# Interleaving row-tiled matmuls across two PSUM banks in the RWKV-7 chunk stages, with one product moved to another bank tag

A Trainium2 kernel in Tile, reviewed for correctness before it was run.

## The reference

~~~python
import math
import jax, jax.numpy as jnp
from jax import lax
import numpy as np
D_MODEL = 1024
BATCH = 1
SEQ = 1024
DEPTH = 2
N_AB_LAYERS = (DEPTH + 1) // 2
N_C_LAYERS = DEPTH // 2
RG_WIDTH = D_MODEL
RG_BLOCKS = 8
RG_BLOCK_DIM = RG_WIDTH // RG_BLOCKS
RG_CONV = 4
RG_C = 8.0
HG_WIDTH = D_MODEL
HG_HEAD_DIM = 128
HG_HEADS = HG_WIDTH // HG_HEAD_DIM
HG_CHUNK = 64
AB_IN_WIDTH = 2 * RG_WIDTH + 4 * HG_WIDTH
AB_MIX_WIDTH = RG_WIDTH + HG_WIDTH
AB_SPLITS = [RG_WIDTH, 2 * RG_WIDTH, 2 * RG_WIDTH + HG_WIDTH,
             2 * RG_WIDTH + 2 * HG_WIDTH, 2 * RG_WIDTH + 3 * HG_WIDTH]
RW_WIDTH = 2 * D_MODEL
RW_HEAD_DIM = 64
RW_HEADS = RW_WIDTH // RW_HEAD_DIM
RW_LORA = 64
RMS_EPS = 1e-6
GN_EPS = 64e-5
kernel_name = "hybrid_rglru_hgrn2_rwkv7_trunk"
def rms_norm(x, g):
    x32 = x.astype(jnp.float32)
    y = x32 * lax.rsqrt(jnp.mean(x32 * x32, axis=-1, keepdims=True) + RMS_EPS)
    return (y * g.astype(jnp.float32)).astype(x.dtype)
def causal_depthwise_conv(x, w, b):
    c = x.shape[-1]
    y = lax.conv_general_dilated(
        x, w.astype(x.dtype)[:, None, :], window_strides=(1,),
        padding=[(RG_CONV - 1, 0)], dimension_numbers=("NWC", "WIO", "NWC"),
        feature_group_count=c)
    return y + b.astype(x.dtype)
def rg_lru(x, w_a, b_a, w_x, b_x, lam):
    bsz, s, _ = x.shape
    xb = x.reshape(bsz, s, RG_BLOCKS, RG_BLOCK_DIM)
    gate_r = jax.nn.sigmoid(jnp.einsum("bsnc,ncd->bsnd", xb, w_a).reshape(bsz, s, RG_WIDTH) + b_a)
    gate_i = jax.nn.sigmoid(jnp.einsum("bsnc,ncd->bsnd", xb, w_x).reshape(bsz, s, RG_WIDTH) + b_x)
    log_a = -RG_C * gate_r * jax.nn.softplus(-lam)
    a = jnp.exp(log_a)
    mult = jnp.sqrt(-jnp.expm1(2.0 * log_a))
    u = mult * (gate_i * x)
    def combine(left, right):
        return (left[0] * right[0], right[0] * left[1] + right[1])
    _, h = lax.associative_scan(combine, (a, u), axis=1)
    return h
def hgrn2_mix(q, f_pre, v, lb):
    bsz, s, _ = q.shape
    n = s // HG_CHUNK
    log_f = jnp.log(lb + (1.0 - lb) * jax.nn.sigmoid(f_pre))
    k = (1.0 - lb) * jax.nn.sigmoid(-f_pre)
    def to_chunks(t):
        return t.reshape(bsz, n, HG_CHUNK, HG_HEADS, HG_HEAD_DIM).transpose(0, 3, 1, 2, 4)
    q, k, v, log_f = to_chunks(q), to_chunks(k), to_chunks(v), to_chunks(log_f)
    cum = jnp.cumsum(log_f, axis=3)
    total = cum[:, :, :, -1:, :]
    q_dec = q * jnp.exp(cum)
    k_inv = k * jnp.exp(-cum)
    k_end = k * jnp.exp(total - cum)
    causal = jnp.tril(jnp.ones((HG_CHUNK, HG_CHUNK), dtype=bool))
    scores = jnp.where(causal, jnp.einsum("bhnld,bhnmd->bhnlm", q_dec, k_inv), 0.0)
    o_intra = jnp.einsum("bhnlm,bhnme->bhnle", scores, v)
    def step(state, inp):
        q_c, k_c, v_c, dec_c = inp
        o_c = jnp.einsum("bhld,bhde->bhle", q_c, state)
        state = state * dec_c[..., None] + jnp.einsum("bhld,bhle->bhde", k_c, v_c)
        return state, o_c
    xs = (jnp.moveaxis(q_dec, 2, 0), jnp.moveaxis(k_end, 2, 0), jnp.moveaxis(v, 2, 0),
          jnp.moveaxis(jnp.exp(total[:, :, :, 0, :]), 2, 0))
    state0 = jnp.zeros((bsz, HG_HEADS, HG_HEAD_DIM, HG_HEAD_DIM), jnp.float32)
    _, o_inter = lax.scan(step, state0, xs)
    o = o_intra + jnp.moveaxis(o_inter, 0, 2)
    return o.transpose(0, 2, 3, 1, 4).reshape(bsz, s, HG_HEADS, HG_HEAD_DIM)
def rglru_hgrn2_layer(h, norm_g, w_in, conv_w, conv_b, w_a, b_a, w_x, b_x, lam, lb, hg_g, w_out):
    bsz, s, _ = h.shape
    u = rms_norm(h, norm_g).astype(jnp.float32)
    z = u @ w_in
    xa, ga, q, f_pre, iv, gb = jnp.split(z, AB_SPLITS, axis=-1)
    xa = causal_depthwise_conv(xa, conv_w, conv_b)
    ya = rg_lru(xa, w_a, b_a, w_x, b_x, lam) * jax.nn.silu(ga)
    o = hgrn2_mix(q, f_pre, iv, lb)
    o = o * lax.rsqrt(jnp.mean(o * o, axis=-1, keepdims=True) + RMS_EPS) * hg_g
    yb = o.reshape(bsz, s, HG_WIDTH) * jax.nn.silu(gb)
    out = jnp.concatenate([ya, yb], axis=-1) @ w_out
    return h + out.astype(h.dtype)
def rwkv7_scan(r, decay, k, v, kk, a):
    bsz = r.shape[0]
    def step(state, inp):
        r_t, w_t, k_t, v_t, kk_t, a_t = inp
        s_kk = jnp.einsum("bhvk,bhk->bhv", state, kk_t)
        state = (state * w_t[:, :, None, :]
                 - s_kk[..., None] * (kk_t * a_t)[:, :, None, :]
                 + v_t[..., None] * k_t[:, :, None, :])
        y_t = jnp.einsum("bhvk,bhk->bhv", state, r_t)
        return state, y_t
    xs = tuple(jnp.moveaxis(t, 1, 0) for t in (r, decay, k, v, kk, a))
    state0 = jnp.zeros((bsz, RW_HEADS, RW_HEAD_DIM, RW_HEAD_DIM), jnp.float32)
    _, y = lax.scan(step, state0, xs)
    return jnp.moveaxis(y, 0, 1)
def rwkv7_layer(h, norm_g, mu, w_r, w_k, w_v, w_g, w0, w1, w2, a0, a1, a2,
                k_k, k_a, r_k, lnx_g, lnx_b, w_o):
    bsz, s, _ = h.shape
    u = rms_norm(h, norm_g).astype(jnp.float32)
    delta = jnp.pad(u, ((0, 0), (1, 0), (0, 0)))[:, :-1] - u
    mu = mu.astype(jnp.float32)
    x_r, x_w, x_k, x_v, x_a, x_g = (u + delta * mu[i] for i in range(6))
    def heads(t):
        return t.reshape(bsz, s, RW_HEADS, RW_HEAD_DIM)
    r = x_r @ w_r
    k_raw = x_k @ w_k
    v = x_v @ w_v
    gate = jax.nn.silu(x_g @ w_g)
    w_log = -jax.nn.softplus(-(w0 + jnp.tanh(x_w @ w1) @ w2)) - 0.5
    decay = jnp.exp(-jnp.exp(w_log))
    a = jax.nn.sigmoid(a0 + (x_a @ a1) @ a2)
    kk = heads(k_raw * k_k)
    kk = kk / jnp.maximum(jnp.sqrt(jnp.sum(kk * kk, axis=-1, keepdims=True)), 1e-12)
    k = heads(k_raw * (1.0 + (a - 1.0) * k_a))
    r, v, decay, a = heads(r), heads(v), heads(decay), heads(a)
    y = rwkv7_scan(r, decay, k, v, kk, a)
    mean = jnp.mean(y, axis=-1, keepdims=True)
    var = jnp.mean(jnp.square(y - mean), axis=-1, keepdims=True)
    y = ((y - mean) * lax.rsqrt(var + GN_EPS)).reshape(bsz, s, RW_WIDTH) * lnx_g + lnx_b
    bonus = (jnp.sum(r * k * r_k, axis=-1, keepdims=True) * v).reshape(bsz, s, RW_WIDTH)
    out = ((y + bonus) * gate) @ w_o
    return h + out.astype(h.dtype)
def setup_inputs(seed: int = 0) -> dict:
    key = jax.random.key(seed)
    ks = iter(jax.random.split(key, 40))
    f32 = jnp.float32
    def nrm(shape, scale):
        return jax.random.normal(next(ks), shape, f32) * scale
    x = nrm((BATCH, SEQ, D_MODEL), 1.0)
    ab_norm_g = 1.0 + nrm((N_AB_LAYERS, D_MODEL), 0.02)
    ab_w_in = nrm((N_AB_LAYERS, D_MODEL, AB_IN_WIDTH), D_MODEL ** -0.5)
    rg_conv_w = nrm((N_AB_LAYERS, RG_CONV, RG_WIDTH), RG_CONV ** -0.5)
    rg_conv_b = nrm((N_AB_LAYERS, RG_WIDTH), 0.02)
    rg_w_a = nrm((N_AB_LAYERS, RG_BLOCKS, RG_BLOCK_DIM, RG_BLOCK_DIM), RG_BLOCK_DIM ** -0.5)
    rg_b_a = nrm((N_AB_LAYERS, RG_WIDTH), 0.02)
    rg_w_x = nrm((N_AB_LAYERS, RG_BLOCKS, RG_BLOCK_DIM, RG_BLOCK_DIM), RG_BLOCK_DIM ** -0.5)
    rg_b_x = nrm((N_AB_LAYERS, RG_WIDTH), 0.02)
    a_pow = jax.random.uniform(next(ks), (N_AB_LAYERS, RG_WIDTH), f32, minval=0.9, maxval=0.999)
    p = a_pow ** (1.0 / RG_C)
    rg_lambda = jnp.log(p) - jnp.log1p(-p)
    hg_lb_logits = nrm((N_AB_LAYERS + 1, HG_WIDTH), 0.1)
    hg_norm_g = 1.0 + nrm((N_AB_LAYERS, HG_HEAD_DIM), 0.02)
    ab_w_out = nrm((N_AB_LAYERS, AB_MIX_WIDTH, D_MODEL), AB_MIX_WIDTH ** -0.5)
    c_norm_g = 1.0 + nrm((N_C_LAYERS, D_MODEL), 0.02)
    c_mu = jax.random.uniform(next(ks), (N_C_LAYERS, 6, D_MODEL), f32)
    c_w_r = nrm((N_C_LAYERS, D_MODEL, RW_WIDTH), D_MODEL ** -0.5)
    c_w_k = nrm((N_C_LAYERS, D_MODEL, RW_WIDTH), D_MODEL ** -0.5)
    c_w_v = nrm((N_C_LAYERS, D_MODEL, RW_WIDTH), D_MODEL ** -0.5)
    c_w_g = nrm((N_C_LAYERS, D_MODEL, RW_WIDTH), D_MODEL ** -0.5)
    c_w0 = jnp.linspace(-6.0, -1.0, RW_WIDTH, dtype=f32)[None, :] + nrm((N_C_LAYERS, RW_WIDTH), 0.1)
    c_w1 = nrm((N_C_LAYERS, D_MODEL, RW_LORA), D_MODEL ** -0.5)
    c_w2 = nrm((N_C_LAYERS, RW_LORA, RW_WIDTH), 0.5 * RW_LORA ** -0.5)
    c_a0 = nrm((N_C_LAYERS, RW_WIDTH), 0.1)
    c_a1 = nrm((N_C_LAYERS, D_MODEL, RW_LORA), D_MODEL ** -0.5)
    c_a2 = nrm((N_C_LAYERS, RW_LORA, RW_WIDTH), RW_LORA ** -0.5)
    c_k_k = 0.85 + nrm((N_C_LAYERS, RW_WIDTH), 0.02)
    c_k_a = 1.0 + nrm((N_C_LAYERS, RW_WIDTH), 0.02)
    c_r_k = nrm((N_C_LAYERS, RW_HEADS, RW_HEAD_DIM), 0.1)
    c_lnx_g = 1.0 + nrm((N_C_LAYERS, RW_WIDTH), 0.02)
    c_lnx_b = nrm((N_C_LAYERS, RW_WIDTH), 0.02)
    c_w_o = nrm((N_C_LAYERS, RW_WIDTH, D_MODEL), RW_WIDTH ** -0.5)
    final_g = 1.0 + nrm((D_MODEL,), 0.02)
    return {
        "x": x, "ab_norm_g": ab_norm_g, "ab_w_in": ab_w_in, "rg_conv_w": rg_conv_w,
        "rg_conv_b": rg_conv_b, "rg_w_a": rg_w_a, "rg_b_a": rg_b_a, "rg_w_x": rg_w_x,
        "rg_b_x": rg_b_x, "rg_lambda": rg_lambda, "hg_lb_logits": hg_lb_logits,
        "hg_norm_g": hg_norm_g, "ab_w_out": ab_w_out, "c_norm_g": c_norm_g, "c_mu": c_mu,
        "c_w_r": c_w_r, "c_w_k": c_w_k, "c_w_v": c_w_v, "c_w_g": c_w_g, "c_w0": c_w0,
        "c_w1": c_w1, "c_w2": c_w2, "c_a0": c_a0, "c_a1": c_a1, "c_a2": c_a2,
        "c_k_k": c_k_k, "c_k_a": c_k_a, "c_r_k": c_r_k, "c_lnx_g": c_lnx_g,
        "c_lnx_b": c_lnx_b, "c_w_o": c_w_o, "final_g": final_g,
    }
def reference(x, ab_norm_g, ab_w_in, rg_conv_w, rg_conv_b, rg_w_a, rg_b_a, rg_w_x, rg_b_x,
              rg_lambda, hg_lb_logits, hg_norm_g, ab_w_out, c_norm_g, c_mu, c_w_r, c_w_k,
              c_w_v, c_w_g, c_w0, c_w1, c_w2, c_a0, c_a1, c_a2, c_k_k, c_k_a, c_r_k,
              c_lnx_g, c_lnx_b, c_w_o, final_g):
    lb_table = jnp.cumsum(jax.nn.softmax(hg_lb_logits.astype(jnp.float32), axis=0), axis=0)
    h = x
    for layer in range(DEPTH):
        j = layer // 2
        if layer % 2 == 0:
            h = rglru_hgrn2_layer(h, ab_norm_g[j], ab_w_in[j], rg_conv_w[j], rg_conv_b[j],
                                  rg_w_a[j], rg_b_a[j], rg_w_x[j], rg_b_x[j], rg_lambda[j],
                                  lb_table[j], hg_norm_g[j], ab_w_out[j])
        else:
            h = rwkv7_layer(h, c_norm_g[j], c_mu[j], c_w_r[j], c_w_k[j], c_w_v[j], c_w_g[j],
                            c_w0[j], c_w1[j], c_w2[j], c_a0[j], c_a1[j], c_a2[j], c_k_k[j],
                            c_k_a[j], c_r_k[j], c_lnx_g[j], c_lnx_b[j], c_w_o[j])
    return rms_norm(h, final_g)
_first_inputs = setup_inputs
def setup_inputs(seed=0):
    import zlib
    import numpy as np
    out = dict(_first_inputs(seed))
    spreads = {}
    factors = {'rg_b_a': 53.199,
     'rg_b_x': 39.221,
     'hg_norm_g': 5.592,
     'c_norm_g': 3.232,
     'c_w1': 3.719,
     'c_w2': 3.681,
     'c_a0': 3.614,
     'c_k_k': 64.0,
     'c_k_a': 6.612,
     'c_lnx_g': 56.592,
     'c_lnx_b': 59.12,
     'final_g': 8.416}
    for name, (base, spread) in spreads.items():
        noise = np.random.default_rng([zlib.crc32(name.encode()), seed]).standard_normal(out[name].shape)
        drawn = base * np.exp(spread * noise) if base else spread * noise
        out[name] = __import__('jax').numpy.asarray(drawn.astype(out[name].dtype))
    for name, factor in factors.items():
        out[name] = (out[name] * factor).astype(out[name].dtype)
    return out
_narrow_inputs = setup_inputs
def setup_inputs(seed=0):
    out = dict(_narrow_inputs(seed))
    wider = {'c_k_k': 6.76, 'c_lnx_g': 3.96, 'c_lnx_b': 3.95, 'final_g': 3.26}
    for name, times in wider.items():
        mean = out[name].mean()
        out[name] = (mean + times * (out[name] - mean)).astype(out[name].dtype)
    return out
_drawn_inputs = setup_inputs
def setup_inputs(seed=0):
    import zlib
    import numpy as np
    out = dict(_drawn_inputs(seed))
    spreads = {}
    factors = {}
    for name, (base, spread) in spreads.items():
        noise = np.random.default_rng([zlib.crc32(name.encode()), seed]).standard_normal(out[name].shape)
        drawn = base * np.exp(spread * noise) if base else spread * noise
        out[name] = __import__('jax').numpy.asarray(drawn.astype(out[name].dtype))
    for name, factor in factors.items():
        out[name] = (out[name] * factor).astype(out[name].dtype)
    return out
~~~

## The kernel before

This version passed the check below.

Parts that the change does not touch are left out, as marked.

~~~python
import math
from contextlib import ExitStack
import concourse.bass as bass
import concourse.tile as tile
from concourse import mybir
from concourse.masks import make_identity
from concourse._compat import with_exitstack
F32 = mybir.dt.float32
F32R = mybir.dt.float32r
BF16 = mybir.dt.bfloat16
U32 = mybir.dt.uint32
AF = mybir.ActivationFunctionType
ALU = mybir.AluOpType
AX = mybir.AxisListType
PSUM = bass.MemoryType.PSUM
DRAM = bass.MemoryType.DRAM
P = 128
T = 1024
D = 1024
TH = 512
TQ = 256
NK = D // P
NCH = TH // 64
NPAIR = 16
KAPPA = math.exp(-0.5)
@with_exitstack
def trunk_kernel(ctx: ExitStack, tc: tile.TileContext, I, out, dbg=None):
    nc = tc.nc
    V, S, G, PE = nc.vector, nc.scalar, nc.gpsimd, nc.tensor
    mult, add, sub = ALU.mult, ALU.add, ALU.subtract
    cp = ctx.enter_context(tc.tile_pool(name="cp", bufs=1))
    cg = ExitStack()
    c0 = cg.enter_context(tc.tile_pool(name="c0", bufs=1, side="right"))
    big = ctx.enter_context(tc.tile_pool(name="big", bufs=1))
    ps0 = ExitStack()
    wp = [ps0.enter_context(tc.tile_pool(name="wp", bufs=1))]
    nw = [dict(wst=4, w=2)]
    pp = [ps0.enter_context(tc.tile_pool(name="pp", bufs=1, space=PSUM))]
    nb_ = [dict(g=3, m=2, q=2, e=1)]
    dp = ctx.enter_context(tc.tile_pool(name="dp", bufs=1, space=DRAM))
    def bank(tag):
        return lambda name: pp[0].tile([P, 512], F32, tag=tag, bufs=nb_[0][tag], name=name)
    pg, pm, pe_, pq_, pb_, ps_, ph_, py_ = (bank(t) for t in "gmeqbshy")
    def after(later, earlier):
        tc.add_manual_dep(later.ins, earlier.ins.name,
# ... lines 46 to 49 left out
    pre = pres.enter_context(tc.tile_pool(name="pre", bufs=1, side="right"))
    xts = []
    for tb in range(8):
        xt = pre.tile([P, D], F32, tag="xt", bufs=8, name=f"xt{tb}")
# ... lines 54 to 57 left out
    tp = setup.enter_context(tc.tile_pool(name="tp", bufs=1))
    ident = cp.tile([P, P], F32, name="ident")
    make_identity(nc, ident)
    onesr = c0.tile([P, P], F32R, name="onesr")
    bd = cp.tile([P, P], F32, name="bd")
    triu = c0.tile([P, P], F32, name="triu")
    rwm = cp.tile([P, P], F32, name="rwm")
    cols = cp.tile([P, 3], F32, name="cols")
# ... lines 66 to 71 left out
    strict = tp.tile([P, P], F32, name="strict")
# ... lines 73 to 79 left out
    tmpc = tp.tile([P, P], F32, name="tmpc")
# ... lines 81 to 84 left out
    cent = cp.tile([P, P], F32, name="cent")
    V.scalar_tensor_tensor(cent, tmpc, -1.0 / 64, ident, op0=mult, op1=add)
    eye = cp.tile([P, 8, 32], F32, name="eye")
# ... lines 88 to 98 left out
    def params(gi, queue):
        grp = groups[gi]
        n = sum(r for _, r in grp)
        rows = tp.tile([P, P], F32, name=f"rows{gi}")
# ... lines 103 to 116 left out
        pt = cp.tile([P, P], F32, name=f"prm{gi}")
# ... lines 118 to 125 left out
    y0d = [[dp.tile([4, P, TH], F32, name=f"y0d{hf}{g}") for g in range(4)] for hf in range(2)]
    h1d = dp.tile([T, D], F32, name="h1d")
    u1d = [dp.tile([P, NK, TH], F32, name=f"u1d{hf}") for hf in range(2)]
    gd = dp.tile([4, 8, P, 2, TQ], F32, name="gd")
    y1d = [[dp.tile([4, P, TH], F32, name=f"y1d{hf}{g}") for g in range(4)] for hf in range(2)]
    cd = dp.tile([4, 8, P, 2, TQ], F32, name="cd")
    ad = dp.tile([4, 8, P, 2, TQ], F32, name="ad")
    lact = None
    def load_w(src, k, c, name):
# ... lines 135 to 137 left out
        for q in range(2):
            ks = slice(q * k2, (q + 1) * k2)
            st = wp[0].tile([P, k2, c], F32, tag="wst", bufs=nw[0]["wst"], name=f"wst_{name}")
# ... lines 141 to 145 left out
    def wsplit(st, k2, c, name, pool=False):
        h = wp[0].tile([P, k2, c], F32R, tag="wH", bufs=nw[0]["w"], name=f"wH_{name}")
        l = wp[0].tile([P, k2, c], F32R, tag="wL", bufs=nw[0]["w"], name=f"wL_{name}")
# ... lines 149 to 151 left out
    def xtile(i, w, name):
        return big.tile([P, TH], F32R, tag="xHxL"[2 * w:2 * w + 2] + "2" * (i >= 12), bufs=4 if i >= 12 else 12,
# ... lines 154 to 162 left out
    def rms_rstd(pool, ss, n, width, name):
        v = pool.tile([P, n], F32, tag="rs_v", bufs=2, name=f"rsv_{name}")
        r = pool.tile([P, n], F32, tag="rs_r", bufs=2, name=f"rsr_{name}")
        t = pool.tile([P, n], F32, tag="rs_t", bufs=2, name=f"rst_{name}")
# ... lines 167 to 221 left out
    for hf in range(2):
        ss = pre.tile([P, 4], F32, tag="ss", bufs=2, name=f"ss{hf}")
        xh4 = xts[hf * 4:hf * 4 + 4]
        for tb in range(4):
            jk = pre.tile([P, D], BF16, tag="jk", bufs=2, name="jk")
# ... lines 227 to 245 left out
    small = c0.tile([P, 12, 8], F32, name="small")
# ... lines 247 to 274 left out
    kam1 = cp.tile([P, 16], F32, name="kam1")
# ... lines 276 to 279 left out
    r0 = es.enter_context(tc.tile_pool(name="r0", bufs=1, side="right"))
    hts = [r0.tile([P, 4, D], F32, name="ht0")]
    l0 = ctx.enter_context(ExitStack())
    w0 = l0.enter_context(tc.tile_pool(name="w0", bufs=1))
    def W0(tag, name=None, bufs=1, shape=(P, TH), dtype=F32):
        return w0.tile(list(shape), dtype, tag=tag, bufs=bufs, name=name or tag)
# ... lines 286 to 502 left out
    l0.close()
    hr = (slice(0, 64), slice(64, 128))
    ur = (slice(64, 128), slice(0, 64))
    lor = []
    def shifted(new, t0, n, k):
# ... lines 508 to 525 left out
    lo = lop.enter_context(tc.tile_pool(name="lo", bufs=1))
    def lonew(use, shape):
        return lo.tile(list(shape), F32, tag=use, bufs=dict(u=2, dl=1, xm=2)[use], name=use)
    ws = []
    def lora_w():
        for w1 in ("c_w1", "c_a1"):
            hs, ls = [], []
            v = I[w1][0].rearrange("(k p) c -> p k c", p=P)
            for q in range(2):
                st = wp[0].tile([P, 4, P], F32, tag="wst", bufs=nw[0]["wst"], name="l1st")
                for d in range(2):
                    (nc.sync if d else nc.scalar).dma_start(st[:, :, d * 64:(d + 1) * 64], v[:, q * 4:q * 4 + 4])
                h = lo.tile([P, 4, P], F32R, name=f"{w1}h{q}")
                l = lo.tile([P, 4, P], F32R, name=f"{w1}l{q}")
# ... lines 540 to 544 left out
    def lora(hf):
        pss = [pq_("lora"), (pq_ if nb_[0]["q"] > 1 else pe_)("lora")]
        for k in range(NK):
            u, dl = shifted(lonew, hf * TH, TH, k)
            for j, i in ((0, 1), (1, 4)):
                xh = lo.tile([P, TH], F32R, tag="lxh", bufs=2, name="lxh")
                xl = lo.tile([P, TH], F32R, tag="lxl", bufs=2, name="lxl")
# ... lines 552 to 556 left out
        fl = lo.tile([P, TH], F32R, name=f"lorl{hf}")
        fs = []
        for j, act in ((0, AF.Tanh), (1, AF.Copy)):
            f = lo.tile([P, TH], F32, tag="lf", bufs=2, name="lf")
            S.activation(f, pss[j], act)
            fh = lo.tile([P, TH], F32R, name=f"lorh{hf}{j}")
            S.copy(fh, f)
            V.tensor_tensor(fl[hr[j]], f[hr[j]], fh[hr[j]].bitcast(F32), op=sub)
            fs.append(fh)
        lor.append((fs, fl))
    e0 = es.enter_context(tc.tile_pool(name="e0", bufs=1))
    hts.append(e0.tile([P, 4, D], F32, name="ht1"))
    op0 = []
    for hf in range(2):
# ... lines 571 to 576 left out
        op0.append(out_proj(hf, y0d, I["ab_w_out"][0], ((0, 2), (1, 3)) if hf == 0 else ((0, 2, 1, 3),),
                            lambda: r0.tile([P, 2, TH], F32, tag="yst", bufs=2, name="yst"), start0,
                            lambda i: pg(f"acc{i}"), fin0))
    def norm1(hf):
        ht = hts[hf]
        ss = e0.tile([P, 4], F32, tag="ss", bufs=2, name=f"ss1{hf}")
        for tb in range(4):
            t0 = hf * TH + tb * P
            nc.sync.dma_start(h1d[t0:t0 + P, :], ht[:, tb, :])
            jk = e0.tile([P, D], BF16, tag="jk", bufs=1, name="jk")
            S.activation(jk, ht[:, tb, :], AF.Square, accum_out=ss[:, tb:tb + 1])
        rstd = rms_rstd(e0, ss, 4, D, f"h{hf}")
        for tb in range(4):
            V.tensor_scalar(ht[:, tb, :], ht[:, tb, :], rstd[:, tb:tb + 1], None, op0=mult)
        for k in range(NK):
            ps = pm("hT")
            for tb in range(4):
                PE.transpose(ps[:, tb * P:(tb + 1) * P], ht[:, tb, k * P:(k + 1) * P], ident)
            uk = e0.tile([P, TH], F32, tag="uk", bufs=3, name="uk")
            S.activation(uk, ps, AF.Copy, scale=prm["c_norm_g"][:, k:k + 1])
            nc.sync.dma_start(u1d[hf][:, k, :], uk)
    xg = {}
    def mix_g(hf):
        xh, xl = xtiles("g", hf)
        for k in range(NK):
            u, dl = shifted(lonew, hf * TH, TH, k)
            mix(lonew("xm", (P, TH)), u, dl, 5, k, xh[k], xl[k])
        xg[hf] = xh, xl
    sigs = []
    def put(d, hf, p, o):
        nc.scalar.dma_start(d[2 * hf:2 * hf + 2, p // 2, :, p % 2].rearrange("q p t -> p q t"),
                            o.rearrange("p (q t) -> p q t", t=TQ))
    def gate(hf, p):
        w = load_w(I["c_w_g"][0][:, p * P:(p + 1) * P], NK, P, "g")
        ps = pg("gr")
        gemm(ps, w, *xg[hf])
        o = lo.tile([P, TH], F32, tag="gro", bufs=3, name="gro")
        sigs.append(S.activation(o, ps, AF.Sigmoid))
        V.tensor_tensor(o, ps, o, op=mult)
        put(gd, hf, p, o)
    run(op0[0])
    run(op0[1], 1)
    norm1(0)
    run(op0[1], 1)
    lora_w()
    lora(0)
    run(op0[1])
    mix_g(0)
    norm1(1)
    pre = 6
    for p in range(pre):
        gate(0, p)
    lora(1)
    es.close()
    gr = lop.enter_context(tc.tile_pool(name="gr", bufs=1))
    sm64 = gr.tile([P, TH], F32, name="sm64")
    G.memset(sm64, 1.0)
    G.memset(sm64.rearrange("p (c t) -> p c t", t=64)[:, :, 0:1], 0.0)
    def second(j, p, w):
        cs = slice((p % 4) * P, (p % 4 + 1) * P)
        if p % 4 == 0:
            st = wp[0].tile([P, 512], F32, tag="wst", bufs=nw[0]["wst"], name="l2st")
            for d in range(2):
                nc.sync.dma_start(st[d * 64:(d + 1) * 64, :], I[("c_w2", "c_a2")[j]][0][:, p * P:p * P + 512])
            hl = gr.tile([P, 512], F32R, tag="l2hl", bufs=3, name="l2hl")
            S.copy(hl, st)
            h2 = gr.tile([P, 512], F32R, tag="l2h2", bufs=3, name="l2h2")
            V.tensor_copy(h2[0:64], hl[0:64].bitcast(F32))
            V.tensor_tensor(h2[64:128], st[64:128], hl[64:128].bitcast(F32), op=sub)
            w[:] = [hl, h2]
        hl, h2 = w
        for hf in range(2):
            ps = pq_("lora2")
            PE.matmul(ps, h2[:, cs], lor[hf][0][j], start=True, stop=False)
            PE.matmul(ps, hl[hr[j], cs], lor[hf][1][hr[j]], start=False, stop=True)
            o = gr.tile([P, TH], F32, tag="sec", bufs=3, name="sec")
            act = S.activation(o, ps, AF.Sigmoid, bias=prm["c_w0" if j == 0 else "c_a0"][:, p:p + 1])
            if j == 0:
                o2 = gr.tile([P, TH], F32, tag="cum", bufs=2, name="cum")
                V.tensor_tensor_scan(o2, sm64, o, 0.0, op0=mult, op1=add)
                put(cd, hf, p, o2)
            else:
                put(ad, hf, p, o)
        return act
    l2w = [], []
    for p in range(pre, NPAIR):
        sigs.append(second(0, p - pre, l2w[0]))
        gate(0, p)
    mix_g(1)
    left = [(0, p) for p in range(NPAIR - pre, NPAIR)] + [(1, p) for p in range(NPAIR)]
    for p in range(NPAIR):
        for _ in range(-(-len(left) // (NPAIR - p))):
            j, q = left.pop(0)
            sigs.append(second(j, q, l2w[j]))
        gate(1, p)
    xkv = {}
    def stage_x(qt, new):
        xs = [[[] for w in "hl"] for nm in "krv"]
        for js in ((0, 1), (2,)) if qt == 0 else ((0, 1, 2),):
            for j in js:
                for k in range(0, NK, 2):
                    for w in range(2):
                        x = xtile(0, w, "x").rearrange("p (j t) -> p j t", t=TQ)
                        xs[j][w] += [x[:, 0], x[:, 1]]
            for k in range(NK):
                u, dl = shifted(new, qt * TQ, TQ, k)
                for j in js:
                    mix(new("xm", (P, TQ)), u, dl, (2, 0, 3)[j], k, xs[j][0][k], xs[j][1][k])
        xkv[qt] = xs
    stage_x(0, lonew)
    lop.close()
    cg.close()
    ps0.close()
    u1 = ctx.enter_context(ExitStack())
    pp[0] = u1.enter_context(tc.tile_pool(name="pp1", bufs=1, space=PSUM))
    wp[0] = u1.enter_context(tc.tile_pool(name="wp1", bufs=1))
    nw[0] = dict(wst=4, w=3)
    w1p = u1.enter_context(tc.tile_pool(name="w1", bufs=1))
    def W1(tag, bufs=1, shape=(P, TH), dtype=F32, name=None):
        return w1p.tile(list(shape), dtype, tag=tag, bufs=bufs, name=name or tag)
    def ch(t, w=64):
        return t.rearrange("p (c t) -> p c t", t=w)
    def eo(t):
        return t.rearrange("p (g e t) -> p g e t", e=2, t=64)
    pcnt = dict(g=2, m=2, b=1, s=1, h=1, y=1)
    pmap = {u_: t for t, us in dict(
        g="g",
        m="pn pb pa pat pbt",
        b="pvt pr0 pl pl2",
        s="pvr p1 p2",
        h="ph",
        y="py",
    ).items() for u_ in us.split()}
    def pu(use):
        return pp[0].tile([P, 512], F32, tag=pmap[use], bufs=pcnt[pmap[use]], name=use)
    xb = W1("xb", shape=(P, 8, P))
    G.memset(xb, 0.0)
    gen = [None]
    bdr = W1("bdr", shape=(P, P), dtype=F32R)
    V.tensor_copy(bdr, bd)
    def headsum(x, use):
        ps = pu(use)
        PE.matmul(ps, bd, x, start=True, stop=True)
        return ps
    def headsum2(x, use):
        ps = pu(use)
        h, l = W1("sqa", dtype=F32R), W1("hsl", dtype=F32R)
        S.copy(h, x)
        G.tensor_tensor(l, x, h.bitcast(F32), op=sub)
        PE.matmul(ps, bdr, h, start=True, stop=False)
        PE.matmul(ps, bdr, l, start=False, stop=True)
        return ps
    def fill(n=1):
        for _ in range(n):
            if gen[0] is not None and next(gen[0], True) is True:
                gen[0] = None
    def spare(w, name):
        return big.tile([P, TH], F32, tag=("xH2", "xL2")[w], bufs=4, name=name)
    sper = W1("sper", shape=(P, NPAIR, 64))
    id2 = W1("id2", shape=(P, 64))
    for h in range(2):
        V.tensor_copy(id2[hr[h]], ident[hr[h], hr[h]])
    def xnew(use, shape):
        tag = dict(u="P", dl="uv", xm="xm")[use]
        return W1(tag, bufs=dict(P=4, uv=4, xm=3)[tag], shape=shape, name=use)
    tabs = S.preload_act_table_set("natural_log_exp_and_others")
    for i in sigs:
        after(tabs, i)
    order_w = [(nm, W, p_ * TQ, q) for _ in range(4) for p_ in range(8)
               for nm, W in (("kr", I["c_w_k"][0]), ("r", I["c_w_r"][0]), ("v", I["c_w_v"][0])) for q in range(4)]
    loaded, parts = [], []
    def piece(i):
        while len(loaded) < min(i + 4, len(order_w)):
            nm, W, c0, q = order_w[len(loaded)]
            st = wp[0].tile([P, 2, TQ], F32, tag="wst", bufs=nw[0]["wst"], name=f"w_{nm}")
            nc.sync.dma_start(st, W[:, c0:c0 + TQ].rearrange("(k p) c -> p k c", p=P)[:, q * 2:q * 2 + 2])
            loaded.append(st)
        while len(parts) < min(i + 2, len(order_w)):
            j = len(parts)
            parts.append(wsplit(loaded[j], 2, TQ, order_w[j][0], j > 0))
        return parts[i]
    def stage_g(u):
        for j, (x, nm) in enumerate(zip(xkv[u["qt"]], ("kr", "r", "v"))):
            ps = pu("g")
            for k in range(NK):
                wh, wl = piece(((u["qt"] * 8 + u["pp"]) * 3 + j) * 4 + k // 2)
                for i in range(2):
                    cs = slice(i * P, (i + 1) * P)
                    o = ps[:, i * TQ:(i + 1) * TQ]
                    h, l = wh[:, k % 2, cs], wl[:, k % 2, cs]
                    PE.matmul(o, h, x[0][k], start=(k == 0 and i == 0), stop=False, skip_group_check=True)
                    PE.matmul(o, h, x[1][k], start=False, stop=False, skip_group_check=True)
                    PE.matmul(o, l, x[0][k], start=False, stop=(k == NK - 1), skip_group_check=True)
                if k < NK - 1:
                    yield
            u[nm] = W1(nm, bufs=3) if nm == "v" else spare(0, nm)
            S.copy(u[nm], ps)
            yield
    def halves(tag, bufs, shape):
        return [W1(tag, bufs=bufs, shape=shape) for _ in range(2)]
    def two(pp_):
        return [(slice(i * TQ, (i + 1) * TQ), slice(2 * pp_ + i, 2 * pp_ + i + 1)) for i in range(2)]
    def stage_a(u):
        qt, pp_ = u["qt"], u["pp"]
        kr = u["kr"]
        vb = u["v"]
        rt = u["r"]
        cum = W1("cum", bufs=2)
        nc.scalar.dma_start(cum, cd[qt, pp_].rearrange("p i t -> p (i t)"))
        a = spare(1, "a")
        nc.scalar.dma_start(a, ad[qt, pp_].rearrange("p i t -> p (i t)"))
        lamt = W1("lam", bufs=1, shape=(P, NCH, 65))
        G.memset(lamt[:, :, 0:1], 1.0)
        after(S.activation(lamt[:, :, 1:65], ch(cum), AF.Exp, scale=-KAPPA), tabs)
        lc = W1("lc", bufs=6, shape=(P, NCH))
        G.tensor_scalar(lc, lamt[:, :, 64], 1.0, None, op0=mult)
        li = cum
        S.activation(li, cum, AF.Exp, scale=KAPPA)
        k = spare(1, "k")
        for h_, c1 in two(pp_):
            S.activation(k[:, h_], a[:, h_], AF.Identity, scale=prm["c_k_a"][:, c1], bias=kam1[:, c1])
        V.tensor_tensor(k, kr, k, op=mult)
        sq = W1("sqa", bufs=1)
        for h_, c1 in two(pp_):
            S.activation(sq[:, h_], kr[:, h_], AF.Square, scale=prm["c_k_k"][:, c1])
        pn = headsum(sq, "pn")
        V.tensor_scalar(sq, pn, 1e-24, None, op0=ALU.max)
        fill()
        S.activation(sq, sq, AF.Ln)
        S.activation(sq, sq, AF.Exp, scale=-0.5)
        kk = kr
        for h_, c1 in two(pp_):
            V.scalar_tensor_tensor(kk[:, h_], kr[:, h_], prm["c_k_k"][:, c1], sq[:, h_], op0=mult, op1=mult)
        pt = W1("P", bufs=4, shape=(P, 16, 64))
        bk = W1("BK", bufs=1, shape=(P, NCH, P))
        lam2 = lamt.rearrange("p (g e) t -> p g e t", e=2)
        for e in range(2):
            V.scalar_tensor_tensor(pt[:, 1 - e:8:2], eo(kk)[:, :, e], -1.0, lam2[:, :, e, 0:64], op0=mult, op1=mult)
        V.tensor_tensor(pt[:, 8:16], ch(rt), lamt[:, :, 1:65], op=mult)
        G.tensor_tensor(kk, kk, a, op=mult)
        bk4 = bk.rearrange("p (g e) (j t) -> p g (e j) t", e=2, j=2)
        G.tensor_tensor(bk4[:, :, 0:4:3], eo(k), eo(li), op=mult)
        V.tensor_tensor(bk4[:, :, 1:3], eo(kk), eo(li), op=mult)
        for h_, c1 in two(pp_):
            V.scalar_tensor_tensor(rt[:, h_], rt[:, h_], prm["c_r_k"][:, c1], k[:, h_], op0=mult, op1=mult)
        pb = headsum2(rt, "pb")
        bv = W1("bv", bufs=4)
        V.tensor_tensor(bv, pb, vb, op=mult)
        am = halves("am", 4, (P, 2, 4, 192))
        nd = dp.tile([NCH * 2 * 4160], F32, tag="nd", bufs=2, name="nd")
        ndw = nd.rearrange("(g h e x) -> g h e x", h=2, e=2, x=4160)
        for q in range(2):
            pas = [pu("pa") for h in range(2)]
            for h, c in [(h, c) for h in range(2) for c in range(4)]:
                i = q * 4 + c
                PE.matmul(pas[h][:, c * P:(c + 1) * P], bk[hr[h], i, :],
                          pt[hr[h], i ^ 1:i + 9:8 + i - (i ^ 1)], start=True, stop=True)
            for h in range(2):
                pa = pas[h]
                V.tensor_tensor(am[q][:, h, :, 0:P], pa.rearrange("p (c t) -> p c t", t=P),
                                rwm.unsqueeze(1).broadcast_to([P, 4, P]), op=mult)
                for e in range(2):
                    nc.sync.dma_start(
                        ndw[q * 2:q * 2 + 2, h, 1 - e, 0:4096].rearrange("g (m t) -> m g t", t=64),
                        am[q][ur[e], h, e::2, 0:64])
        nb = W1("nb", bufs=1, shape=(P, 32, 32))
        for g in range(4):
            nc.sync.dma_start(nb[32 * g:32 * g + 32], nd.rearrange("(p x) -> p x", x=2080)[:, 0:2048].rearrange(
                "p (m s) -> p m s", s=64)[:, :, 0:32])
        pat = pu("pat")
        for g in range(4):
            PE.transpose(pat[:, g * P:(g + 1) * P], pt[:, 2 * g:2 * g + 2].rearrange("p c t -> p (c t)"), ident)
        ar = W1("ar", bufs=2, shape=(P, 2, 8, 64))
        S.copy(ar[:, 0].rearrange("p c k -> p (c k)"), pat)
        for e in range(2):
            pbt = pu("pbt")
            for g in range(4):
                PE.transpose(pbt[:, g * P:(g + 1) * P], bk[:, 2 * g + e, :], ident)
            for q in range(2):
                S.copy(am[q][:, :, e::2, P:192], pbt[:, q * 256:(q + 1) * 256].rearrange("p (g h d) -> p h g d", h=2, d=64))
        u.update(pt=pt, am=am, ar=ar, bv=bv, nb=nb, lc=lc)
    def cs(c):
        return slice(c * 64, c * 64 + 64)
    def inverse32(u):
        nb = u["nb"]
        xd = dp.tile([4, 8, 32, 32], F32, tag="xd", bufs=2, name="xd")
        xi = W1("xi", bufs=2, shape=(P, 8, 32))
        G.tensor_scalar(xi, eye, 1.0, None, op0=mult)
        tmp = W1("itmp", bufs=1, shape=(P, 128))
        for m in range(31):
            w, n = 31 - m, m // 4 + 1
            if n == 1:
                V.scalar_tensor_tensor(xi[:, 0, m + 1:32], nb[:, m, m + 1:32], xi[:, 0, m:m + 1], xi[:, 0, m + 1:32],
                                       op0=mult, op1=add)
                continue
            t3 = tmp[:, 0:n * w].rearrange("p (i t) -> p i t", t=w)
            V.tensor_tensor(t3, xi[:, 0:n, m:m + 1].broadcast_to([P, n, w]),
                            nb[:, m:m + 1, m + 1:32].broadcast_to([P, n, w]), op=mult)
            V.tensor_tensor(xi[:, 0:n, m + 1:32], xi[:, 0:n, m + 1:32], t3, op=add)
        nc.sync.dma_start(xd.rearrange("g c x t -> g (c x t)").rearrange("g (b y) -> (g b) y", y=256),
                          xi.rearrange("p j t -> p (j t)"))
        x32 = W1("x32", bufs=1, shape=(P, NCH, 32))
        for g in range(4):
            nc.sync.dma_start(x32[g::4], xd[g].rearrange("c x t -> x c t"))
        return x32
    def stage_b(u):
        am = u["am"]
        vT = u["v"]
        uv = halves("uv", 4, (P, 2, 4, 64))
        pvt = pu("pvt")
        for g in range(4):
            PE.matmul(pvt[:, g * P:(g + 1) * P], vT[:, g * P:(g + 1) * P], cent, start=True, stop=True)
        for q in range(2):
            for e in range(2):
                S.copy(uv[q][hr[e], e], pvt[hr[e], q * 256:(q + 1) * 256].rearrange("p (c v) -> p c v", v=64))
        pr0 = pu("pr0")
        for j in range(8):
            for e in range(2):
                c = (j // 2) * 2 + e
                PE.matmul(pr0[ur[e], cs(j)], am[c // 4][hr[e], j % 2, c % 4, 0:64], uv[j // 4][hr[e], e, j % 4, :],
                          start=True, stop=True, tile_position=(hr[e].start, ur[e].start))
        S.copy(u["ar"][:, 1].rearrange("p c v -> p (c v)"), pr0)
        fill()
        x32 = inverse32(u)
        fill()
        x1 = W1("x1", bufs=1, shape=(P, NCH, 32))
        for h in range(2):
            r0 = ur[h].start
            V.transpose(x1[r0:r0 + 32].rearrange("p c t -> p (c t)"), x32[r0:r0 + 32])
        for h in range(2):
            r0 = ur[h].start
            for b in range(2):
                rq = slice(r0 + 32 * b, r0 + 32 * b + 32)
                (S.copy if b else V.tensor_copy)(xb[rq, :, rq], x32[rq])
        pl = pu("pl")
        for c in range(NCH):
            for h in range(2):
                r0 = ur[h].start
                ra, rb = slice(r0, r0 + 32), slice(r0 + 32, r0 + 64)
                ce = (c // 2) * 2 + h
                PE.matmul(pl[rb, c * 32:c * 32 + 32], am[ce // 4][ra, c % 2, ce % 4, 32:64], x1[ra, c, :],
                          start=True, stop=True, tile_position=(r0, r0 + 32))
        for h in range(2):
            rb = slice(ur[h].start + 32, ur[h].start + 64)
            S.copy(x1[rb].rearrange("p c t -> p (c t)"), pl[rb, 0:256])
        fill()
        pl2 = pu("pl2")
        for c in range(NCH):
            for h in range(2):
                r0 = ur[h].start
                ra, rb = slice(r0, r0 + 32), slice(r0 + 32, r0 + 64)
                PE.matmul(pl2[ra, c * 32:c * 32 + 32], x1[rb, c, :], x32[rb, c, :], start=True, stop=True,
                          tile_position=(r0 + 32, r0))
        for h in range(2):
            ra = slice(ur[h].start, ur[h].start + 32)
            S.copy(xb[ra, :, ra.stop:ra.stop + 32], pl2[ra, 0:256].rearrange("p (c t) -> p c t", t=32))
        fill()
        u.update(uv=uv)
    def stage_s(u):
        qt, pp_ = u["qt"], u["pp"]
        lc, pt, am, ar, uv = (u[n_] for n_ in ("lc", "pt", "am", "ar", "uv"))
        t1 = W1("t1", bufs=1, shape=(P, 8, 64))
        for q in range(2):
            p1 = pu("p1")
            for j in range(4):
                PE.matmul(p1[:, j * P:(j + 1) * P], xb[:, q * 4 + j, :], ar[:, :, q * 4 + j, :], start=True, stop=True)
            p1 = p1.rearrange("p (j s c) -> p j s c", s=2, c=64)
            S.copy(t1[:, q * 4:q * 4 + 4], p1[:, :, 0])
            V.tensor_copy(uv[q][ur[0], 0], p1[ur[0], :, 1])
            S.copy(uv[q][ur[1], 1], p1[ur[1], :, 1])
            fill()
        gm = W1("gm", bufs=1, shape=(P, NCH, 64))
        rp = W1("rp", bufs=1, shape=(P, NCH, 64))
        for e in range(2):
            p2 = pu("p2")
            for g in range(4):
                for h in range(2):
                    PE.matmul(p2[hr[h], g * P:(g + 1) * P], t1[ur[e], 2 * g + h, :],
                              am[g // 2][ur[e], h, 2 * (g % 2) + e, 64:192], start=True, stop=True,
                              tile_position=(ur[e].start, hr[h].start))
            p2 = p2.rearrange("p (g s c) -> p g s c", s=2, c=64)
            V.tensor_tensor(gm[:, e::2], p2[:, :, 1], id2.unsqueeze(1).broadcast_to([P, 4, 64]), op=add)
            fill()
            V.tensor_tensor(rp[:, e::2], p2[:, :, 0], pt[:, 8 + e::2], op=add)
            fill()
        ph = pu("ph")
        f = [None, None]
        for c in range(NCH):
            for h in range(2):
                j = (c // 2) * 2 + h
                m_ = PE.matmul(ph[hr[h], cs(c)], am[c // 4][:, h, c % 4, P:192], uv[c // 4][:, c % 2, j % 4, :], start=(c == 0),
                               stop=False, skip_group_check=True)
                if c == 0:
                    f[h] = m_
                else:
                    after(m_, f[h])
        py = pu("py")
        f = [None, None]
        for c in range(NCH):
            for h in range(2):
                j = (c // 2) * 2 + h
                m_ = PE.matmul(py[hr[h], cs(c)], uv[c // 4][:, c % 2, j % 4, :], am[c // 4][:, h, c % 4, 64:128],
                               start=(c == 0), stop=False, skip_group_check=True)
                if c == 0:
                    f[h] = m_
                else:
                    after(m_, f[h])
        sts = W1("sts", bufs=1, shape=(P, 4, 2, 64))
        st = None if qt == 0 else sper[:, 2 * pp_:2 * pp_ + 2, :]
        for c in range(4):
            last = c == 3
            if st is not None and not (last and qt == 3):
                for i in range(2):
                    for h in range(2):
                        PE.matmul(ph[hr[h], cs(4 * i + c)], gm[hr[h], 4 * i + c, :], st[hr[h], i, :], start=False, stop=True,
                                  tile_position=(hr[h].start, hr[h].start), skip_group_check=True)
            if st is not None:
                for i in range(2):
                    for h in range(2):
                        PE.matmul(py[hr[h], cs(4 * i + c)], st[hr[h], i, :], rp[hr[h], 4 * i + c, :], start=False, stop=True,
                                  tile_position=(hr[h].start, hr[h].start), skip_group_check=True)
            if last and qt == 3:
                break
            nst = sper[:, 2 * pp_:2 * pp_ + 2, :] if last else sts[:, c]
            V.tensor_tensor(nst, ph.rearrange("p (i c k) -> p i c k", i=2, k=64)[:, :, c],
                            lc.rearrange("p (i c) -> p i c", i=2)[:, :, c:c + 1].broadcast_to([P, 2, 64]), op=mult)
            st = nst
        ysb = W1("ysb", bufs=1, name="ysb")
        S.copy(ysb, py)
        u["py"] = ysb
    def stage_n(u):
        qt, pp_ = u["qt"], u["pp"]
        ysb = u["py"]
        gt = W1("gt", bufs=1)
        nc.scalar.dma_start(gt, gd[qt, pp_].rearrange("p i t -> p (i t)"))
        ysq = W1("ysq", bufs=1, name="ysq")
        S.activation(ysq, ysb, AF.Square)
        pvr = headsum(ysq, "pvr")
        S.activation(ysq, pvr, AF.Ln, scale=1.0 / 64, bias=epsgn)
        S.activation(ysq, ysq, AF.Exp, scale=-0.5)
        V.tensor_tensor(ysq, ysb, ysq, op=mult)
        for h_, c1 in two(pp_):
            V.scalar_tensor_tensor(ysq[:, h_], ysq[:, h_], prm["c_lnx_g"][:, c1], u["bv"][:, h_], op0=mult, op1=add)
            V.scalar_tensor_tensor(gt[:, h_], ysq[:, h_], prm["c_lnx_b"][:, c1], gt[:, h_], op0=add, op1=mult)
        nc.sync.dma_start(y1d[qt // 2][pp_ // 2][2 * (pp_ % 2):2 * (pp_ % 2) + 2, :,
                                                 (qt % 2) * TQ:(qt % 2 + 1) * TQ].rearrange("i p t -> p i t"),
                          gt.rearrange("p (i t) -> p i t", t=TQ))
    def outs(hf):
        ht = [None] * 4
        ss = W1("ssf", bufs=2, shape=(P, 4))
        sp = W1("ssp", bufs=2, shape=(P, 4, 4))
        def fin1(pi, tb, dq, acc):
            if ht[tb] is None:
                ht[tb] = W1("am", bufs=4, shape=(P, D), name="hf")
                nc.scalar.dma_start(ht[tb], h1d[hf * TH + tb * P:hf * TH + (tb + 1) * P, :])
            h_ = ht[tb][:, dq * 256:(dq + 1) * 256]
            V.tensor_tensor(h_, acc, h_, op=add)
            jk = W1("itmp", bufs=1, shape=(P, 256), dtype=BF16, name="jkf")
            S.activation(jk, h_, AF.Square, accum_out=sp[:, tb, dq:dq + 1])
            if hf:
                G.tensor_tensor(h_, h_, fgb[0][:, dq * 256:(dq + 1) * 256], op=mult)
        yield from out_proj(hf, y1d, I["c_w_o"][0], ((0, 1, 2, 3),),
                            lambda: W1("P", bufs=4, shape=(P, 2, TH), name="yst"), lambda: None,
                            bank, fin1)
        V.tensor_reduce(ss, sp, axis=AX.X, op=add)
        rstd = rms_rstd(w1p, ss, 4, D, f"f{hf}")
        if hf == 0:
            nc.sync.dma_start(fgb[0], I["final_g"].rearrange("(o d) -> o d", o=1).broadcast_to([P, D]))
        for tb in range(4):
            r0 = hf * TH + tb * P
            if hf == 0:
                V.scalar_tensor_tensor(ht[tb], ht[tb], rstd[:, tb:tb + 1], fgb[0], op0=mult, op1=mult)
            elif tb % 2:
                S.activation(ht[tb], ht[tb], AF.Copy, scale=rstd[:, tb:tb + 1])
            else:
                V.tensor_scalar(ht[tb], ht[tb], rstd[:, tb:tb + 1], None, op0=mult)
            (nc.scalar if tb % 2 else nc.sync).dma_start(out[0, r0:r0 + P, :], ht[tb])
    banks = [0]
    def bank(i):
        t = "mmgg"[banks[0] % 4]
        banks[0] += 1
        return pp[0].tile([P, 512], F32, tag=t, bufs=pcnt[t], name="acc")
    fgb = [None]
    outg = [outs(0), outs(1)]
    units = [dict(qt=qt, pp=p) for qt in range(4) for p in range(8)]
    n = len(units)
    d = 3
    for s in range(-d, n + 1):
        if s + d < n:
            if units[s + d]["pp"] == 0 and units[s + d]["qt"]:
                stage_x(units[s + d]["qt"], xnew)
            gen[0] = stage_g(units[s + d])
        if s >= n - 2:
            gen[0] = outg[0]
        for st_ in "snba":
            i = s + "nsba".index(st_) - 1
            if 0 <= i < n:
                (stage_n, stage_s, stage_b, stage_a)["nsba".index(st_)](units[i])
        if s + d < n:
# ... lines 1076 to 1082 left out
_INS = ["x", "ab_norm_g", "ab_w_in", "rg_conv_w", "rg_conv_b", "rg_w_a", "rg_b_a", "rg_w_x", "rg_b_x",
# ... lines 1084 to 1086 left out
_OUTS = [((1, 1024, 1024), "float32")]
def kernel(**inputs):
# ... lines 1089 to 1095 left out
    for name in _INS:
        a = _np.ascontiguousarray(inputs[name])
        arrays[f"in_{name}_dram"] = a
        args[name] = nc.dram_tensor(f"in_{name}_dram", a.shape, _mybir.dt.from_np(a.dtype), kind="ExternalInput").ap()
    shape, dtype = _OUTS[0]
    o = nc.dram_tensor("out_0_dram", shape, _mybir.dt.from_np(_np.dtype(dtype)), kind="ExternalOutput").ap()
# ... lines 1102 to 1106 left out
~~~

## The change

The change alternates matmuls between the upper and lower halves of the PE rows so that neighbouring instructions can overlap in the array. In `stage_a` the `pa` products alternate over `h`. In `stage_s` the even and odd `p2` products are issued together, each into its own PSUM bank, so that two row tiles never share a bank. The odd product takes a bank of the `m` tag under the new use name `p2o`, which keeps the total at eight banks.

~~~diff
--- before.py
+++ after.py
@@ -700,9 +700,9 @@
         return t.rearrange("p (g e t) -> p g e t", e=2, t=64)
     pcnt = dict(g=2, m=2, b=1, s=1, h=1, y=1)
     pmap = {u_: t for t, us in dict(
         g="g",
-        m="pn pb pa pat pbt",
+        m="pn pb pa pat pbt p2o",
         b="pvt pr0 pl pl2",
         s="pvr p1 p2",
         h="ph",
         y="py",
@@ -826,9 +826,9 @@
         nd = dp.tile([NCH * 2 * 4160], F32, tag="nd", bufs=2, name="nd")
         ndw = nd.rearrange("(g h e x) -> g h e x", h=2, e=2, x=4160)
         for q in range(2):
             pas = [pu("pa") for h in range(2)]
-            for h, c in [(h, c) for h in range(2) for c in range(4)]:
+            for c, h in [(c, h) for c in range(4) for h in range(2)]:
                 i = q * 4 + c
                 PE.matmul(pas[h][:, c * P:(c + 1) * P], bk[hr[h], i, :],
                           pt[hr[h], i ^ 1:i + 9:8 + i - (i ^ 1)], start=True, stop=True)
             for h in range(2):
@@ -946,16 +946,17 @@
             S.copy(uv[q][ur[1], 1], p1[ur[1], :, 1])
             fill()
         gm = W1("gm", bufs=1, shape=(P, NCH, 64))
         rp = W1("rp", bufs=1, shape=(P, NCH, 64))
-        for e in range(2):
-            p2 = pu("p2")
-            for g in range(4):
-                for h in range(2):
-                    PE.matmul(p2[hr[h], g * P:(g + 1) * P], t1[ur[e], 2 * g + h, :],
+        p2s = [pu("p2"), pu("p2o")]
+        for g in range(4):
+            for h in range(2):
+                for e in (h, 1 - h):
+                    PE.matmul(p2s[e][hr[h], g * P:(g + 1) * P], t1[ur[e], 2 * g + h, :],
                               am[g // 2][ur[e], h, 2 * (g % 2) + e, 64:192], start=True, stop=True,
                               tile_position=(ur[e].start, hr[h].start))
-            p2 = p2.rearrange("p (g s c) -> p g s c", s=2, c=64)
+        for e in range(2):
+            p2 = p2s[e].rearrange("p (g s c) -> p g s c", s=2, c=64)
             V.tensor_tensor(gm[:, e::2], p2[:, :, 1], id2.unsqueeze(1).broadcast_to([P, 4, 64]), op=add)
             fill()
             V.tensor_tensor(rp[:, e::2], p2[:, :, 0], pt[:, 8 + e::2], op=add)
             fill()
~~~

## The check

The check is the build for the chip, then a run in the instruction-level simulator with its race detector on. The run must end, and the outputs must be finite and agree with the reference within bounds. The ways it can end:

A. it passes
B. a data race: two accesses to the same memory (SBUF, PSUM or DRAM) that nothing orders, a PSUM bank conflict among them
C. a semaphore race: a wait that different increments can meet, or an increment or clear that is not ordered with a wait and can change what the wait sees
D. deadlock or hang: instructions wait on each other for ever, whether the build finds the cycle, the simulator stops, or the run times out
E. NaN or inf turns up in an output or on the way
F. wrong values: finite, but they differ from the reference by more than the check allows
G. a read of memory that was never written or still holds another tile's data, or an access out of bounds
H. the build refuses the kernel: no space, an operand or instruction that the hardware rules do not allow, or a check of the builder such as low-precision accumulation
I. the chip stops the program with an error

## The review, before the run

**PSUM budget.** `pcnt = dict(g=2, m=2, b=1, s=1, h=1, y=1)` is still eight banks. `p2` stays on `s`, and `p2o` becomes one more user of the two `m` banks.

**Row tiles against banks: safe.** The PSUM page of the Trainium skill says that two row tiles may not write one bank × quadrant at once. In the new `p2s` loop, bank `p2s[e]` is only written from rows `ur[e]`. In `stage_a`, `pas[h]` is only written from rows `hr[h]`. Neighbours with different row tiles always target different banks.

**Values and flags: safe.** Each matmul is its own `start=True, stop=True` group with the same operands, output columns and `tile_position` as before. Nothing accumulates across groups, so clearing bits in another column does no harm. The evacuations into `gm[:, e::2]` and `rp[:, e::2]` index as before.

**`pas` order: safe.** Both `m` banks were already needed per `q`. The four matmuls of each still precede its evacuation.

**Steady state of tag `m`: safe.** In one trip, `stage_s(s)` writes `p2o`. Later `stage_a(s+2)` writes `pn`, `pb`, `pa`, `pat` and `pbt`, all short-lived. `pa` may wait for `am` slots of unit `s`, but `p2o(s)` comes earlier in the tag. `fill()` then runs `stage_g`, which uses only `g`.

**The tail: least trust.** From `if s >= n - 2: gen[0] = outg[0]`, `fill()` runs the output projection. Its accumulators come from `t = "mmgg"[banks[0] % 4]`, so the first two are both `m` banks. That was harmless before, because the last `stage_a` (unit n-1) runs at s = n-3 and nothing else used `m` afterwards. Now `p2o` does.

What frees an accumulator is `fin1`:
- It reads `acc` together with `ht[tb]`.
- `ht[tb]` is allocated by `W1("am", bufs=4, shape=(P, D), name="hf")`.
- Tag `am` has four slots, and each unit holds two through `halves("am", 4, ...)`.
- At s = n-2, units n-2 and n-1 hold all four.
- The first slot to return belongs to unit n-2. It returns only after every reader in `stage_s(n-2)`, and the `p2s` matmuls are among those readers.

In code order `stage_s(n-2)` runs two `fill()` calls in the `p1` loop, then writes `p2o`. If those two steps start both accumulators, the cycle closes:
1. `p2o(n-2)` needs an `m` slot, and both belong to open accumulators.
2. An accumulator is released after `fin1`, which needs `ht`, hence an `am` slot.
3. That `am` slot needs the matmuls into `p2o(n-2)`.

Reordering cannot help, because tiles of one tag are first written in code order.

The body of `out_proj` is left out, so its yields must be inferred. `fin1` takes 256-column blocks for four `tb`, which makes two 512-wide banks per `dq`. The `wst` shape `[P, 2, 256]` suggests a weight load per group of four k-tiles. A yield per (`dq`, group) gives 16 steps, equal to the ten plus six fills of the trips s = n-2 and s = n-1. Under that layout both banks open in the first step. A first yield after loading y would open them in the second, which is still too early. Only a y load spread over two or more yields lets `p2o(n-2)` in first.

In that case `p2o(n-1)` might still pass: the accumulator of `tb` 0 and 1 could take the two `am` slots of unit n-2 and finish.

**Other shared slots in the tail.** `yst` shares tag `P` (four slots) with two live `pt` tiles, leaving two to rotate. The x tiles are free after `stage_g(n-1)` and `stage_a(n-1)`. The old version passed with these, and the change leaves them alone.

**Uninitialised reads and numerics.** All of `p2s[e]` is written before it is read, since 4 `g` × 128 columns × both `hr[h]` cover the bank. The arithmetic is the same.

Chances: A 22%, B 3%, C 1%, D 68%, E 1%, F 2%, G 1%, H 2%, I 0%.

Forecast: D

## The result

The version deadlocked.

~~~text
DeadlockException: Deadlock detected!
Tile fgb_30235 (needed by I-31149, InstDMACopy from kernel.py::1045) is waiting for a slot of tag 'sper' of pool 'w1' (bufs=1); all of that tag's slots are held by sper_10498.
Tile p2o_29757 (needed by I-29759, InstMatmult from kernel.py::954) is waiting for a slot of tag 'm' of pool 'pp1' (bufs=2); all of that tag's slots are held by acc_29732, acc_29733.
Tile hf_30356 (needed by I-30357, InstDMACopy from kernel.py::1032) is waiting for a slot of tag 'am' of pool 'w1' (bufs=4); all of that tag's slots are held by am_29090, am_29091, am_29568, am_29569.
Tile yst_31192 (needed by I-31193, InstDMACopy from kernel.py::185) is waiting for a slot of tag 'P' of pool 'w1' (bufs=4); all of that tag's slots are held by P_29071, P_29549, yst_31172, yst_31182.
Tile y00_31174 (needed by I-31176, InstTensorCopy from kernel.py::189) is waiting for a slot of tag 'xH' of pool 'big' (bufs=12); all of that tag's slots are held by y00_29645, y010_29695, y011_29699, y01_29649, y02_29655, y03_29659, y04_29665, y05_29669, y06_29675, y07_29679, y08_29685, y09_29689.
Tile gt_30221 (needed by I-30222, InstDMACopy from kernel.py::1012) is waiting for a slot of tag 'gt' (without tag= or offset=, a tile's tag is its name) of pool 'w1' (bufs=1); all of that tag's slots are held by gt_30207.
Tile p1_30077 (needed by I-30078, InstMatmult from kernel.py::942) is waiting for a slot of tag 's' of pool 'pp1' (bufs=1); all of that tag's slots are held by p1_30063.
Tile t1_30062 (needed by I-30068, InstTensorCopy from kernel.py::944) is waiting for a slot of tag 't1' (without tag= or offset=, a tile's tag is its name) of pool 'w1' (bufs=1); all of that tag's slots are held by t1_29723.
Tile wH_o_30700 (needed by I-30702, InstTensorCopy from kernel.py::149) is waiting for a slot of tag 'wH' of pool 'wp1' (bufs=3); all of that tag's slots are held by wH_o_30634, wH_o_30640, wH_o_30694.
Tile wst_o_30818 (needed by I-30819, InstDMACopy from kernel.py::141) is waiting for a slot of tag 'wst' of pool 'wp1' (bufs=4); all of that tag's slots are held by wst_o_30698, wst_o_30752, wst_o_30758, wst_o_30812.
If the tiles on a line above must be live at the same time, raise bufs= for their tag or give some of them another tag.
  line 1103, in kernel: with _tile.TileContext(nc, schedule_with_timeline_sim=True) as tc:
~~~

## The repair

A later version passed the same check. Against the failing version:

~~~diff
--- before.py
+++ after.py
@@ -695,23 +695,23 @@
     def W1(tag, bufs=1, shape=(P, TH), dtype=F32, name=None):
         return w1p.tile(list(shape), dtype, tag=tag, bufs=bufs, name=name or tag)
     def ch(t, w=64):
         return t.rearrange("p (c t) -> p c t", t=w)
     def eo(t):
         return t.rearrange("p (g e t) -> p g e t", e=2, t=64)
     pcnt = dict(g=2, m=2, b=1, s=1, h=1, y=1)
     pmap = {u_: t for t, us in dict(
         g="g",
-        m="pn pb pa pat pbt p2o",
+        m="pn pb pa pat pbt",
         b="pvt pr0 pl pl2",
         s="pvr p1 p2",
         h="ph",
-        y="py",
+        y="py p2o",
     ).items() for u_ in us.split()}
     def pu(use):
         return pp[0].tile([P, 512], F32, tag=pmap[use], bufs=pcnt[pmap[use]], name=use)
     xb = W1("xb", shape=(P, 8, P))
     G.memset(xb, 0.0)
     gen = [None]
     bdr = W1("bdr", shape=(P, P), dtype=F32R)
     V.tensor_copy(bdr, bd)
     def headsum(x, use):
~~~

## Which parts matter

Each of these was run through the same check:

- only the part of the repair at lines 708 to 708 (from `y="py",`) of the failing version: passed the check

## Why

**Fault.** `m="pn pb pa pat pbt p2o"` makes `p2o` compete for the two `m` banks with the output projection, whose first two accumulators take both: `t = "mmgg"[banks[0] % 4]`.

**Which trip.** `stage_n` produces 14 numbers (tiles and instructions), and gt_30207 and gt_30221 are 14 apart. Two `stage_n` calls with no other stage between them occur only for units n-2 and n-1, at s = n-1 and s = n. `stage_s` for qt = 3 produces 109 numbers. With six fills of six numbers that is 145, exactly the distance from t1_30062 to gt_30207. So t1_30062 belongs to `stage_s(n-1)` and t1_29723 to `stage_s(n-2)`.

**Order in code.**
1. In `stage_s(n-2)`, t1_29723 is followed by one `p1` tile, four matmuls and three copies (29724 to 29731). The next numbers are acc_29732 and acc_29733. The first `fill()` of the `p1` loop therefore created both accumulator tiles.
2. p2o_29757 comes next. With g = 0 and h = 0 the `p2` matmul is 29758 and the `p2o` matmul is I-29759, the waiter named by the tool.
3. hf_30356, the `ht[tb]` of the first `fin1`, comes later than both, and after the last `stage_n`.

**The cycle.** p2o waits for an accumulator. An accumulator is released only after `V.tensor_tensor(h_, acc, h_, op=add)`, which needs hf. hf waits for an `am` slot. The four slots are held by two pairs, am_29090/91 and am_29568/69, of units n-2 and n-1. The first pair is read by the matmuls into p2o (`am[g // 2][ur[e], h, ...]`). The last reads of the second are in `stage_s(n-1)`, which waits for t1_29723, itself read by the p2o matmuls. Slots of one tag are granted in code order, so no reordering opens the ring.

The accumulators' own weights were not the obstacle. The first refused `wH` tile is 30700 and the first refused `wst` tile is 30818, both later than hf. The other lines of the message are consequences:
- t1_30062, p1_30077 and gt_30221 wait behind the stalled `stage_s(n-2)`.
- fgb waits for `sper`, which the last units still read.
- yst_31192 and y00_31174 belong to later projection work.

The version before passed because its `p2` stayed on tag `s`, and after the last `stage_a` only the accumulators used `m`.

**Repair.** `y="py p2o"` moves the tile to the `y` bank, which no accumulator uses. Within a unit p2o is evacuated into `gm` and `rp` before `py` is written. The slot of the next unit's p2o is released by `S.copy(ysb, py)`. That copy needs the one `ysb` slot and so the previous unit's `stage_n`, which still comes earlier in code than the next p2o. No slot on this path is an `m` bank or belongs to an accumulator, so the ring above is broken.

The run of line 708 alone passed. `pmap` is built in the order g, m, b, s, h, y, so with `p2o` listed under both tags the later `y` wins. Deleting it from the `m` line only tidies. The new matmul orders in `stage_a` and `stage_s` stay in the passing version and are not at fault.

**Not settled.** The body of `out_proj` is left out. The `y0…` tiles are numbered before t1_29723, so the generator had already advanced by then, in lines not printed. Whether `p2o(n-1)` would also have stuck is not run. Nor is the cost of sharing one bank between `p2o` and `py`.

## On a chip

Slot allocation fails while the kernel is built, so this version yields no program to run on a chip. If these waits were emitted all the same, the engines would stop for ever: the Trainium skill's "Debugging Trainium Hangs" lists unsatisfiable dependencies among the usual causes of a kernel-level hang. That last case is not run.

## The review in hindsight

The forecast was right and named the ring, of which the tool printed the first and third links and the code gives the others: p2o waits for the accumulators, they for hf, hf for `am`, and `am` for the p2o matmuls. The deciding step was to ask who else takes tag `m` in the last trips, then to follow an accumulator's release through `fin1` to `hf`, which sits on tag `am`.

One inference was wrong without changing the result. The review guessed "A yield per (`dq`, group) gives 16 steps", so that the projection would end with the sixteen fills. The tool's numbers fit steps of six numbers each in `stage_s(n-1)`. They also place hf_30356 after the last `stage_n`, so the first accumulator pair stays open past the whole loop. The generator is finer than guessed and holds the banks longer. The left-out `out_proj` body was needed to see this by reading. Both accumulator tiles were created in the first `fill()` of `stage_s(n-2)`, for their numbers follow directly on the first `p1` copies, though the generator had already been advanced through its `y0…` tiles before that.

## What to carry to other kernels

When a tile is moved to another PSUM tag, list every user of that tag in every phase, the tail and interleaved generators included, not only the steady state. For each holder, follow what its release needs. If that chain passes through another tag whose slots the new waiter's own instruction keeps alive, and the holders come first in code and fill the tag, the build can deadlock. Here the `y` tag, whose one other user comes after the new tile in the same stage and which no generator uses, passed the check with a single slot; the release chain of such a tag needs the same tracing.
